# A change to a kernel

A Trainium2 kernel in Tile. Each change is traced through the code before it is run; then its result is given, and at the end why.

## The inputs

From the reference program:

~~~python
D_MODEL = 1024
BATCH = 1
SEQ = 1024
DEPTH = 1
CHUNK = 64
W_LRU = D_MODEL
LRU_HEADS = 16
LRU_HEAD_DIM = W_LRU // LRU_HEADS
CONV_WIDTH = 4
LRU_C = 8.0
W_POOL = D_MODEL
POOL_WINDOWS = (2, 4, 8, 16)
POOL_GROUPS = len(POOL_WINDOWS)
POOL_GROUP_DIM = W_POOL // POOL_GROUPS
LN_EPS = 1e-5
DEEPNORM_ALPHA = (2.0 * DEPTH) ** 0.25
DEEPNORM_BETA = (8.0 * DEPTH) ** -0.25
IN_WIDTH = 2 * W_LRU + 2 * W_POOL + 2 * D_MODEL
kernel_name = "hybrid_rglru_multiscale_pool_gated"
_drawn_inputs = setup_inputs
def setup_inputs(seed: int = 0) -> dict:
    key = jax.random.key(seed)
    ks = jax.random.split(key, 20)
    f32 = jnp.float32
    x = jax.random.normal(ks[0], (BATCH, SEQ, D_MODEL), f32)
    w_in = jax.random.normal(ks[1], (DEPTH, D_MODEL, IN_WIDTH), f32) * D_MODEL ** -0.5
    b_in = 0.01 * jax.random.normal(ks[2], (DEPTH, IN_WIDTH), f32)
    conv_w = jax.random.normal(ks[3], (DEPTH, CONV_WIDTH, W_LRU), f32) * CONV_WIDTH ** -0.5
    conv_b = 0.01 * jax.random.normal(ks[4], (DEPTH, W_LRU), f32)
    w_rgate = jax.random.normal(ks[5], (DEPTH, LRU_HEADS, LRU_HEAD_DIM, LRU_HEAD_DIM), f32) * LRU_HEAD_DIM ** -0.5
    b_rgate = 0.01 * jax.random.normal(ks[6], (DEPTH, W_LRU), f32)
    w_igate = jax.random.normal(ks[7], (DEPTH, LRU_HEADS, LRU_HEAD_DIM, LRU_HEAD_DIM), f32) * LRU_HEAD_DIM ** -0.5
    b_igate = 0.01 * jax.random.normal(ks[8], (DEPTH, W_LRU), f32)
    a_c = jax.random.uniform(ks[9], (DEPTH, W_LRU), f32, 0.9, 0.999)
    sig = a_c ** (1.0 / LRU_C)
    lru_lambda = jnp.log(sig) - jnp.log1p(-sig)
    w_pool = jax.random.normal(ks[10], (DEPTH, POOL_GROUPS, POOL_GROUP_DIM, POOL_GROUP_DIM), f32) * POOL_GROUP_DIM ** -0.5
    b_pool = 0.01 * jax.random.normal(ks[11], (DEPTH, W_POOL), f32)
    pool_scale = 1.0 + 0.1 * jax.random.normal(ks[12], (DEPTH, W_POOL), f32)
    w_proj_a = jax.random.normal(ks[13], (DEPTH, W_LRU, D_MODEL), f32) * (W_LRU ** -0.5 * DEEPNORM_BETA)
    w_proj_b = jax.random.normal(ks[14], (DEPTH, W_POOL, D_MODEL), f32) * (W_POOL ** -0.5 * DEEPNORM_BETA)
    w_out = jax.random.normal(ks[15], (DEPTH, D_MODEL, D_MODEL), f32) * (D_MODEL ** -0.5 * DEEPNORM_BETA)
    b_out = 0.01 * jax.random.normal(ks[16], (DEPTH, D_MODEL), f32)
    ln_gain = 1.0 + 0.02 * jax.random.normal(ks[17], (DEPTH, D_MODEL), f32)
    ln_bias = 0.02 * jax.random.normal(ks[18], (DEPTH, D_MODEL), f32)
    return {"x": x, "w_in": w_in, "b_in": b_in, "conv_w": conv_w, "conv_b": conv_b,
            "w_rgate": w_rgate, "b_rgate": b_rgate, "w_igate": w_igate, "b_igate": b_igate,
            "lru_lambda": lru_lambda, "w_pool": w_pool, "b_pool": b_pool, "pool_scale": pool_scale,
            "w_proj_a": w_proj_a, "w_proj_b": w_proj_b, "w_out": w_out, "b_out": b_out,
            "ln_gain": ln_gain, "ln_bias": ln_bias}
def setup_inputs(seed=0):
    import zlib
    import numpy as np
    out = dict(_drawn_inputs(seed))
    spreads = {}
    factors = {'b_in': 8.0,
     'conv_b': 8.0,
     'w_rgate': 2.686,
     'b_rgate': 200.0,
     'b_igate': 200.0,
     'b_pool': 8.0,
     'pool_scale': 6.966,
     'b_out': 6.838,
     'ln_gain': 23.812,
     'ln_bias': 24.028}
    for name, (base, spread) in spreads.items():
        noise = np.random.default_rng([zlib.crc32(name.encode()), seed]).standard_normal(out[name].shape)
        drawn = base * np.exp(spread * noise) if base else spread * noise
        out[name] = __import__('jax').numpy.asarray(drawn.astype(out[name].dtype))
    for name, factor in factors.items():
        out[name] = (out[name] * factor).astype(out[name].dtype)
    return out
~~~

## The kernel

This version passes the check below.

~~~python
from contextlib import ExitStack
import concourse.bass as bass
import concourse.tile as tile
from concourse import mybir
from concourse._compat import with_exitstack
F32 = mybir.dt.float32
F32R = mybir.dt.float32r
AF = mybir.ActivationFunctionType
ALU = mybir.AluOpType
P = 128
S = 1024
D = 1024
NK = D // P
H = 512
ALPHA = 2.0 ** 0.25
LRU_C = 8.0
EPS = 1e-5
WINDOWS = (2, 4, 8, 16)
PAD = 16
WARM = 8
NW = 14
NWORK = 10
FIRST = 100000
AHEAD = 500
C_BIN = 0
C_CONVB = 48
C_CONVW = 56
C_BR = 88
C_BI = 96
C_LAM = 104
C_BP = 112
C_PS = 120
NPC = 128
@with_exitstack
def layer_kernel(ctx: ExitStack, tc: tile.TileContext, xq, x, w_in, par, wg, w_pool, wpa, wpb, w_out, rows, out):
    nc = tc.nc
    def pool(name, bufs, space=None):
        kw = {} if space is None else {"space": space}
        return ctx.enter_context(tc.tile_pool(name=name, bufs=bufs, **kw))
    const = pool("const", 1)
    xpool = pool("xpool", 28)
    wpool = pool("wpool", NW)
    kpool = pool("kpool", NWORK)
    epool = pool("epool", 4)
    gpool = pool("gpool", 2)
    psum = pool("psum", 8, bass.MemoryType.PSUM)
    dram = pool("dram", 8, bass.MemoryType.DRAM)
    def xt(name, dt=F32R, shape=(P, 2, H)):
        return xpool.tile(list(shape), dt, tag="x", name=name)
    def wt(name, dt=F32R, shape=(P, 2, H)):
        return wpool.tile(list(shape), dt, tag="w", name=name)
    def kt(name, dt=F32, w=S):
        return kpool.tile([P, w], dt, tag="k", name=name)
    def et(name):
        return epool.tile([P, H], F32, tag="e", name=name)
    def bank(name):
        return psum.tile([P, H], F32, tag="ps", name=name)
    ctx.enter_context(tc.manual_schedule(engines={mybir.EngineType.PE, mybir.EngineType.Pool}))
    HALF = [slice(0, H), slice(H, S)]
    V, A = nc.vector, nc.scalar
    par_sb = const.tile([P, NPC], F32, name="par_sb")
    def pcol(base, c):
        return par_sb[:, base + c:base + c + 1]
    def split(raw, hi, lo):
        A.copy(hi, raw)
        V.tensor_tensor(lo, raw, hi.bitcast(F32), ALU.subtract)
    def passes(ps, w, m, first, last):
        (wh, wl), (mh, ml) = w, m
        for i, (a, b) in enumerate(((wh, mh), (wh, ml), (wl, mh))):
            nc.tensor.matmul(ps, a, b, start=first and i == 0, stop=last and i == 2, skip_group_check=True)
    KQ = 4
    class Weights:
        def __init__(self, name, w1, w2):
            self.name, self.out, self.tiles = name, {}, {}
            self.ra, self.rb = wt(f"ra_{name}", F32), wt(f"rb_{name}", F32)
            nc.sync.dma_start(self.ra, w1)
            nc.sync.dma_start(self.rb, w2)
        def pair(self, tag, js):
            hi, lo = self.tiles[tag] = wt(f"{tag}h_{self.name}"), wt(f"{tag}l_{self.name}")
            for i, j in enumerate(js):
                self.out[j] = (hi[:, i, :], lo[:, i, :])
            return hi, lo
        def split(self, tag, raw, js):
            split(raw, *self.pair(tag, js))
        def sums67(self):
            ra, rb = self.ra, self.rb
            self.p23, self.p14 = wt(f"p23_{self.name}", F32), wt(f"p14_{self.name}", F32)
            V.tensor_tensor(self.p14[:, 0, :], rb[:, 0, :], rb[:, 1, :], ALU.add)
            V.tensor_tensor(self.p23[:, 0, :], self.p14[:, 0, :], ra[:, 0, :], ALU.add)
            V.tensor_tensor(self.p23[:, 1, :], ra[:, 0, :], rb[:, 0, :], ALU.add)
        def sum53(self):
            V.tensor_tensor(self.p14[:, 1, :], self.p23[:, 0, :], self.ra[:, 1, :], ALU.add)
        def split4(self):
            hl = wt(f"wd_{self.name}")
            split(self.rb[:, 1, :], hl[:, 0, :], hl[:, 1, :])
            self.out[4] = (hl[:, 0, :], hl[:, 1, :])
        def step(self, js):
            if js == "12":
                self.split("wa", self.ra, (1, 2))
            elif js == "67":
                self.sums67()
                self.split("wb", self.p23, (6, 7))
            elif js == "53":
                self.sum53()
                self.split("wc", self.p14, (5, 3))
            else:
                self.split4()
    def product(ps, w, X, j, first, last):
        for q in range(KQ):
            sl = slice(q * P, (q + 1) * P)
            passes(ps, (w[j][0][:, sl], w[j][1][:, sl]), X[j][q], first and q == 0, last and q == KQ - 1)
    class Group:
        def __init__(self, name, w, X, *takes):
            self.name, self.w, self.X, self.takes = name, w, X, takes
        def mul(self, ps, j, first, last):
            product(ps, self.w, self.X, j, first, last)
        def copied(self, n, ps):
            t = et(f"{n}_{self.name}")
            with tc.high_priority(offset=FIRST):
                A.copy(t, ps)
            return t
        def take(self, i, *args):
            with tc.high_priority(offset=FIRST):
                self.takes[i](*args)
        def m1(self):
            self.a = bank(f"a_{self.name}")
            self.mul(self.a, 1, True, False)
            self.t1 = self.copied("m1", self.a)
        def m2(self):
            e = bank(f"e_{self.name}")
            self.mul(e, 2, True, True)
            self.take(0, e, self.t1)
        def m6(self):
            self.mul(self.a, 6, False, False)
            self.u2 = self.copied("u2", self.a)
        def m7(self):
            self.c = bank(f"c_{self.name}")
            self.mul(self.c, 7, True, False)
            self.t7 = self.copied("m7", self.c)
        def m5(self):
            self.mul(self.a, 5, False, False)
            self.take(3, self.a, self.t7)
        def m4(self):
            self.mul(self.c, 4, False, True)
            self.take(2, self.c, self.u2)
        def m3(self):
            self.mul(self.a, 3, False, True)
            self.take(1, self.a)
        def sums(self, between):
            self.m7()
            between()
            self.a = bank(f"a_{self.name}")
            self.mul(self.a, 6, True, False)
            self.u2 = self.copied("u2", self.a)
            self.m4()
            self.m5()
        def rest1(self):
            b = bank(f"b_{self.name}")
            self.mul(b, 1, True, True)
            self.t1 = self.copied("m1", b)
            with tc.high_priority(offset=FIRST):
                self.takes[4](self.t1)
        def rest3(self):
            self.mul(self.a, 3, False, True)
            self.take(1, self.a, self.t1)
    XA, ZA, XB, ZB, GA, GB = (8 * i for i in range(6))
    order = [("G", 0)]
    for c in range(6):
        order += [("A", c), ("G", c + 1)]
    order += [("A", 6), ("G", 7), ("A", 7)] + [("B", c) for c in range(NK)]
    def blocks_of(kind, c):
        if kind == "A":
            return XA + c, ZA + c
        if kind == "B":
            return XB + c, ZB + c
        sec = GA if c < 4 else GB
        return sec + c % 4, sec + c % 4 + 4
    def weights_steps(i):
        kind, c = order[i]
        n1, n2 = blocks_of(kind, c)
        return Weights(f"{kind}{c}", w_in[n1], w_in[n2])
    def load_group(i):
        with tc.high_priority(offset=AHEAD):
            w = weights_steps(i)
            for js in ("67", "53", "4", "12") if i >= len(order) - 2 else ("12", "67", "4", "53"):
                w.step(js)
        return w.out
    gw = {}
    def load_g(c):
        raw = gpool.tile([P, P], F32, tag="gr", name=f"gr{c}")
        hi = gpool.tile([P, P], F32R, tag="gh", name=f"gh{c}")
        lo = gpool.tile([P, P], F32R, tag="gl", name=f"gl{c}")
        nc.sync.dma_start(raw, wg[c])
        split(raw, hi, lo)
        gw[c] = hi, lo
    HEAD = [slice(0, 64), slice(64, 128)]
    LO, HI = HEAD
    sc_a = const.tile([P, 8], F32, name="sc_a")
    sc_t = const.tile([P, 8], F32, name="sc_t")
    nps = const.tile([P, 8], F32, name="nps")
    def both(t, m1):
        for sl in HALF:
            V.tensor_tensor(t[:, sl], t[:, sl], m1, ALU.add)
    y_d = {n: dram.tile([NK, P, S], F32, tag=f"y{n}", name=f"y{n}") for n in "ab"}
    def negative(c):
        return HALF[1 if c < KQ else 0]
    def store_y(n, c, y):
        nc.sync.dma_start(y_d[n][c], y)
    def summed(name, *terms):
        t = dram.tile([KQ, P, H], F32, tag=name, name=name)
        nc.gpsimd.dma_start(t, terms[0])
        for u in terms[1:]:
            add_to(t, u)
        return t
    def add_to(t, u):
        nc.gpsimd.dma_start(t, u, accum_op=ALU.add, max_dma_last_dim=2048)
    def weight_sums(n, w):
        a11, a12, a21, a22 = (w[KQ * i:KQ * i + KQ, :, KQ * k:KQ * k + KQ, :].rearrange("n p k m -> n p (k m)")
                              for i in range(2) for k in range(2))
        p1 = summed(f"p1{n}", a21, a22)
        p2 = summed(f"p2{n}", a11, p1)
        src["w", n] = {1: a11, 2: a12, 4: a22, 5: p1, 6: p2, 7: summed(f"p3{n}", a11, a21),
                       3: summed(f"p4{n}", a12, p2)}
    def input_sums1(n):
        b11, b12 = (y_d[n][0:KQ, :, sl] for sl in HALF)
        t1 = summed(f"t1{n}", b11, b12)
        src["x", n] = {1: b11, 5: t1, 7: summed(f"t3{n}", b12), 6: summed(f"t2{n}", t1), 4: summed(f"t4{n}", t1)}
    def input_sums2(n):
        b21, b22 = (y_d[n][KQ:, :, sl] for sl in HALF)
        for j in (6, 7, 4):
            add_to(src["x", n][j], b22)
        add_to(src["x", n][4], b21)
        src["x", n].update({2: b21, 3: b22})
    src = {}
    def a_outputs(c):
        xp, zt = kt(f"xp{c}", w=S + 3), kt(f"z{c}")
        V.memset(xp[:, 0:3], 0.0)
        def c11(ps, m1):
            V.scalar_tensor_tensor(xp[:, 3:3 + H], ps, pcol(C_BIN + XA, c), m1, ALU.add, ALU.add)
        def c12(ps, rest=None):
            if rest is None:
                A.activation(xp[:, 3 + H:], ps, AF.Identity, bias=pcol(C_BIN + XA, c))
            else:
                V.scalar_tensor_tensor(xp[:, 3 + H:], ps, pcol(C_BIN + XA, c), rest, ALU.add, ALU.add)
        def c21(ps, u2):
            V.tensor_tensor(zt[:, HALF[0]], ps, u2, ALU.add)
        def c22(ps, m7):
            V.tensor_tensor(zt[:, HALF[1]], ps, m7, ALU.add)
        def c2(m1):
            both(zt, m1)
        return (xp, zt), (c11, c12, c21, c22, c2)
    def a_front(c, xp, zt):
        xc = kt(f"xc{c}")
        V.tensor_scalar(xc, xp[:, 0:S], pcol(C_CONVW, 4 * c), pcol(C_CONVB, c), ALU.mult, ALU.add)
        for j in range(1, 4):
            V.scalar_tensor_tensor(xc, xp[:, j:j + S], pcol(C_CONVW, 4 * c + j), xc, ALU.mult, ALU.add)
        xh, xl = kt(f"xch{c}", F32R), kt(f"xcl{c}", F32R)
        split(xc, xh, xl)
        A.activation(zt, zt, AF.Silu, bias=pcol(C_BIN + ZA, c), scale=-1.0)
        return xc, xh, xl
    def a_gates(c, xc, xh, xl, sz):
        gh, gl = gw[c]
        if c + 1 < NK:
            load_g(c + 1)
        r, i = kt(f"r{c}"), kt(f"i{c}")
        for h in range(2):
            pg = [bank(f"ps_g{c}_{h}_{n}") for n in range(2)]
            for k, (w, m) in enumerate(((gh, xh), (gh, xl), (gl, xh))):
                for n in range(2):
                    nc.tensor.matmul(pg[n], w[HEAD[n], :], m[HEAD[n], HALF[h]], start=k == 0, stop=k == 2)
            for t, half, ps, s, cb in ((r, LO, pg[0], LO, C_BR), (r, HI, pg[1], HI, C_BR),
                                       (i, LO, pg[0], HI, C_BI), (i, HI, pg[1], LO, C_BI)):
                A.activation(t[half, HALF[h]], ps[s], AF.Sigmoid, bias=par_sb[s, cb + c:cb + c + 1])
        a = kt(f"a{c}")
        A.activation(a, r, AF.Exp, scale=sc_a[:, c:c + 1])
        t = r
        A.activation(t, r, AF.Tanh, scale=sc_t[:, c:c + 1])
        V.tensor_tensor(i, i, xc, ALU.mult)
        V.scalar_tensor_tensor(i, a, 1.0, i, ALU.add, ALU.mult)
        V.scalar_tensor_tensor(a, a, 1.0, t, ALU.add, ALU.mult)
        V.tensor_scalar(a, a, -1.0, 1.0, ALU.mult, ALU.add)
        A.activation(t, t, AF.Sqrt)
        V.tensor_tensor(i, i, t, ALU.mult)
        hs = t
        V.tensor_tensor_scan(hs, a, i, 0.0, ALU.mult, ALU.add)
        V.tensor_tensor(hs, hs, sz, ALU.mult)
        A.mul(hs[:, negative(c)], hs[:, negative(c)], -1.0)
        store_y("a", c, hs)
        if c == KQ - 1:
            input_sums1("a")
            weight_sums("a", wpa)
            weight_sums("b", wpb)
        elif c == NK - 1:
            input_sums2("a")
    sg_d = {sec: dram.tile([NK, P, S], F32, tag=f"sg{sec}", name=f"sg{sec}") for sec in (GA, GB)}
    def g_outputs(sec, d):
        t = [kt(f"sg{sec}_{d + 4 * i}") for i in range(2)]
        def done(i, h, src, scale):
            A.activation(t[i][:, HALF[h]], src, AF.Sigmoid, bias=pcol(C_BIN + sec, d + 4 * i), scale=scale)
        def c11(ps, m1):
            V.tensor_tensor(t[0][:, HALF[0]], ps, m1, ALU.add)
        def c12(ps, rest=None):
            if rest is not None:
                V.tensor_tensor(rest, ps, rest, ALU.add)
                ps = rest
            done(0, 1, ps, 1.0)
        def c21(ps, u2):
            V.tensor_tensor(t[1][:, HALF[0]], ps, u2, ALU.add)
        def c22(ps, m7):
            V.tensor_tensor(t[1][:, HALF[1]], ps, m7, ALU.add)
        def store(i):
            nc.sync.dma_start(sg_d[sec][d + 4 * i], t[i])
        def finish():
            done(0, 0, t[0][:, HALF[0]], 1.0)
            store(0)
            A.activation(t[1], t[1], AF.Sigmoid, bias=pcol(C_BIN + sec, d + 4), scale=-1.0)
            store(1)
        def plain(i, ps):
            for h in range(2):
                done(i, h, ps[h], 1.0)
            store(i)
        def c2(m1):
            both(t[1], m1)
        finish.plain = plain
        return finish, (c11, c12, c21, c22, c2)
    rcnt = const.tile([P, PAD], F32, name="rcnt")
    for t in range(PAD):
        nc.gpsimd.memset(rcnt[:, t:t + 1], 1.0 / (t + 1))
    mixed = [None] * NK
    szb = [None] * NK
    def b_outputs(c):
        xp, zt = kt(f"xbp{c}", w=S + PAD), kt(f"zb{c}")
        V.memset(xp[:, 0:PAD], 0.0)
        def c11(ps, m1):
            V.scalar_tensor_tensor(xp[:, PAD:PAD + H], ps, pcol(C_BIN + XB, c), m1, ALU.add, ALU.add)
        def c12(ps, rest=None):
            if rest is None:
                A.activation(xp[:, PAD + H:], ps, AF.Identity, bias=pcol(C_BIN + XB, c))
            else:
                V.scalar_tensor_tensor(xp[:, PAD + H:], ps, pcol(C_BIN + XB, c), rest, ALU.add, ALU.add)
        def c21(ps, u2):
            V.tensor_tensor(zt[:, HALF[0]], ps, u2, ALU.add)
        def c22(ps, m7):
            V.tensor_tensor(zt[:, HALF[1]], ps, m7, ALU.add)
        def c2(m1):
            both(zt, m1)
        return (xp, zt), (c11, c12, c21, c22, c2)
    def b_front(c, xp, zt):
        win = WINDOWS[c // 2]
        cur, step, lo = xp, 1, 0
        n = 0
        while step < win:
            nxt = kt(f"sum{n}_{c}", w=S + PAD)
            lo += step
            V.tensor_tensor(nxt[:, lo:], cur[:, lo:], cur[:, lo - step:S + PAD - step], ALU.add)
            cur, step, n = nxt, step * 2, n + 1
        m = cur[:, PAD:]
        e = win - 1
        V.tensor_tensor(m[:, 0:e], m[:, 0:e], rcnt[:, 0:e], ALU.mult)
        V.tensor_tensor(m[:, 0:e], m[:, 0:e], xp[:, PAD:PAD + e], ALU.subtract)
        V.scalar_tensor_tensor(m[:, e:], m[:, e:], 1.0 / win, xp[:, PAD + e:], ALU.mult, ALU.subtract)
        mh, ml = kt(f"mixh{c}", F32R), kt(f"mixl{c}", F32R)
        split(m, mh, ml)
        mixed[c] = (mh, ml)
        A.activation(zt, zt, AF.Silu, bias=pcol(C_BIN + ZB, c), scale=-1.0)
        szb[c] = zt
    wp = {}
    def load_wp(g):
        raw = epool.tile([P, 2, 2 * P], F32, tag="e", name=f"wpr{g}")
        hl = wt(f"wp{g}")
        nc.sync.dma_start(raw, w_pool[g].rearrange("(k p) d -> p k d", p=P))
        r2 = raw.rearrange("p k d -> p (k d)")
        split(r2, hl[:, 0, :], hl[:, 1, :])
        wp[g] = hl
    def b_pool(g):
        hl = wp[g]
        for m in range(2):
            c = 2 * g + m
            y = szb[c]
            for h in range(2):
                ps = bank(f"ps_pool{c}_{h}")
                for k in range(2):
                    sl = slice(k * 2 * P + m * P, k * 2 * P + (m + 1) * P)
                    mh, ml = mixed[2 * g + k]
                    passes(ps, (hl[:, 0, sl], hl[:, 1, sl]), (mh[:, HALF[h]], ml[:, HALF[h]]), k == 0, k == 1)
                V.scalar_tensor_tensor(y[:, HALF[h]], ps, pcol(C_BP, c), y[:, HALF[h]], ALU.add, ALU.mult)
            for sl in HALF:
                A.mul(y[:, sl], y[:, sl], nps[:, c:c + 1] if sl == negative(c) else pcol(C_PS, c))
            store_y("b", c, y)
        if g == 1:
            input_sums1("b")
    begin = ctx.enter_context(ExitStack())
    begin.enter_context(tc.manual_schedule(engines={mybir.EngineType.DVE, mybir.EngineType.Activation}))
    begin.enter_context(tc.high_priority(offset=FIRST))
    warm = kt("warm", F32R, H)
    V.memset(warm.bitcast(F32), 0.0)
    psw = bank("ps_warm")
    for i in range(WARM):
        nc.tensor.matmul(psw, warm[:, 0:P], warm, start=True, stop=True)
    first = blocks_of(*order[0])
    wr, wh, wl = [[f(f"{t}{n}") for n in range(2)] for t, f in
                  (("w0r", lambda n: wt(n, F32)), ("w0h", wt), ("w0l", wt))]
    xr = [[kt(f"xr{q}_{i}", F32) for i in range(2)] for q in range(KQ)]
    x13 = [[xt(f"x13{t}{q}") for t in "hl"] for q in range(KQ)]
    x2 = [xt(f"x2_{q}") for q in range(KQ)]
    xb = [xt(f"xb_{q}") for q in range(KQ)]
    def w0_part(t, n, a, b):
        return t[n].rearrange("p h (k m) -> p h k m", m=P)[:, :, a:b, :]
    def dma_w0(n, a, b):
        nc.sync.dma_start(w0_part(wr, n, a, b), w_in[first[n]].rearrange("p (h k) m -> p h k m", h=2)[:, :, a:b, :])
    def split_w0(n, a, b):
        split(*(w0_part(t, n, a, b) for t in (wr, wh, wl)))
    def dma_x(q, i, sl=slice(0, S)):
        nc.sync.dma_start(xr[q][i][:, sl], xq[q, i][:, sl])
    def quarter(q, kh, h):
        if kh == h:
            return x13[q][0][:, kh, :], x13[q][1][:, kh, :]
        t = x2[q] if kh else xb[q]
        return t[:, 0, :], t[:, 1, :]
    raws = {(0, 0): (0, 0), (1, 1): (0, 1), (0, 1): (1, 0), (1, 0): (1, 1)}
    def split_x(q, kh, h):
        i, p = raws[kh, h]
        split(xr[q][i][:, HALF[p]], *quarter(q, kh, h))
    ps0 = [[bank(f"ps_s{n}_{h}") for h in range(2)] for n in range(2)]
    def mm0(q, kh, h, n):
        sl = slice(q * P, (q + 1) * P)
        passes(ps0[n][h], (wh[n][:, kh, sl], wl[n][:, kh, sl]), quarter(q, kh, h),
               q == 0 and kh == h, q == KQ - 1 and kh != h)
    dma_w0(0, 0, 1)
    dma_x(0, 0, HALF[0])
    dma_w0(1, 0, 1)
    dma_x(0, 0, HALF[1])
    dma_x(0, 1, HALF[0])
    dma_x(0, 1, HALF[1])
    dma_w0(0, 1, KQ)
    dma_x(1, 0)
    dma_w0(1, 1, KQ)
    dma_x(1, 1)
    for q in range(2, KQ):
        dma_x(q, 0)
        dma_x(q, 1)
    nc.sync.dma_start(par_sb, par)
    X = {j: [None] * KQ for j in range(1, 8)}
    t13, t24 = [None] * KQ, [None] * KQ
    for q in range(KQ):
        X[1][q], X[2][q], X[3][q] = quarter(q, 0, 0), quarter(q, 1, 0), quarter(q, 1, 1)
    x57 = [[xt(f"x57{t}{q}") for t in "hl"] for q in range(KQ)]
    x64 = [[xt(f"x64{t}{q}") for t in "hl"] for q in range(KQ)]
    for q in range(KQ):
        for i, (a, b) in enumerate(((5, 6), (7, 4))):
            X[a][q] = (x57[q][0][:, i, :], x57[q][1][:, i, :])
            X[b][q] = (x64[q][0][:, i, :], x64[q][1][:, i, :])
    def hi(raw, t):
        A.copy(t, raw)
    def lo(raw, t, u):
        V.tensor_tensor(u, raw, t.bitcast(F32), ALU.subtract)
    def sum57(q):
        t13[q] = xt(f"t13_{q}", F32)
        r = xr[q][0].rearrange("p (i s) -> p i s", i=2)
        V.tensor_tensor(t13[q], r, xr[q][1][:, HALF[0]].unsqueeze(1).to_broadcast((P, 2, H)), ALU.subtract)
    def hi57(q):
        hi(t13[q], x57[q][0])
    def lo57(q):
        lo(t13[q], *x57[q])
    def sum6(q):
        t24[q] = wt(f"t24_{q}", F32)
        V.scalar_tensor_tensor(t24[q][:, 0, :], t13[q][:, 0, :], -1.0, xr[q][0][:, HALF[1]], ALU.mult, ALU.subtract)
    def sum4(q):
        V.scalar_tensor_tensor(t24[q][:, 1, :], t24[q][:, 0, :], -1.0, xr[q][1][:, HALF[1]], ALU.mult, ALU.subtract)
    def hi64(q, i):
        hi(t24[q][:, i, :], x64[q][0][:, i, :])
    def lo64(q, i):
        lo(t24[q][:, i, :], *(t[:, i, :] for t in x64[q]))
    def parts(q, between=None):
        r = xr[q][0].rearrange("p (i s) -> p i s", i=2)
        todo = [(r, *x13[q])] + [(xr[q][raws[p][0]][:, HALF[raws[p][1]]], *quarter(q, *p)) for p in ((0, 1), (1, 0))]
        if between is not None:
            split(*todo.pop(0))
            between()
        for raw, t, u in todo:
            hi(raw, t)
        for raw, t, u in todo:
            lo(raw, t, u)
        for kh, h in ((0, 0), (1, 1), (0, 1), (1, 0)):
            for n in range(2):
                mm0(q, kh, h, n)
    def each(f, qs, *a):
        for q in qs:
            f(q, *a)
    split_w0(0, 0, 1)
    for kh, h in ((0, 0), (1, 1), (0, 1), (1, 0)):
        split_x(0, kh, h)
        mm0(0, kh, h, 0)
        if kh == h == 0:
            split_w0(1, 0, 1)
        mm0(0, kh, h, 1)
    split_w0(0, 1, KQ)
    parts(1, lambda: split_w0(1, 1, KQ))
    w = weights_steps(1)
    lower, upper = (0, 1), (2, 3)
    each(sum57, lower)
    parts(2)
    each(hi57, lower)
    each(lo57, lower)
    parts(3)
    hi(w.ra, w.pair("wa", (1, 2))[0])
    each(sum57, upper)
    lo(w.ra, *w.tiles["wa"])
    w.sums67()
    w.sum53()
    each(hi57, upper)
    each(lo57, upper)
    w.split("wc", w.p14, (5, 3))
    w.split("wb", w.p23, (6, 7))
    each(sum6, lower)
    each(sum6, upper)
    outs = g_outputs(GA, 0)[0]
    tiles0, takes0 = a_outputs(0)
    g = Group("A0", w.out, X, *takes0)
    f5 = bank("f_A0")
    each(hi64, lower, 0)
    g.m1()
    g.m2()
    outs.plain(0, ps0[0])
    g.mul(f5, 5, True, False)
    t5 = g.copied("m5", f5)
    outs.plain(1, ps0[1])
    each(lo64, lower, 0)
    w.split4()
    g.m7()
    g.mul(f5, 3, False, True)
    each(hi64, upper, 0)
    each(lo64, upper, 0)
    V.tensor_tensor(t5, t5, g.t7, ALU.add)
    each(sum4, lower)
    each(hi64, lower, 1)
    each(lo64, lower, 1)
    each(sum4, upper)
    g.m6()
    each(hi64, upper, 1)
    each(lo64, upper, 1)
    g.take(1, f5, g.u2)
    g.take(3, g.a, t5)
    g.m4()
    begin.close()
    lam = par_sb[:, C_LAM:C_LAM + 8]
    sp = const.tile([P, 8], F32, name="sp")
    y = const.tile([P, 8], F32, name="sp_y")
    z = const.tile([P, 8], F32, name="sp_z")
    z2 = const.tile([P, 8], F32, name="sp_z2")
    acc = const.tile([P, 8], F32, name="sp_acc")
    nl = const.tile([P, 8], F32, name="sp_nl")
    nc.vector.tensor_scalar(nl, lam, -1.0, None, ALU.mult)
    nc.vector.tensor_tensor(y, lam, nl, ALU.min)
    nc.scalar.activation(y, y, AF.Exp)
    nc.vector.tensor_scalar(z, y, 2.0, None, ALU.add)
    nc.vector.reciprocal(z, z)
    nc.vector.tensor_tensor(z, z, y, ALU.mult)
    nc.vector.tensor_tensor(z2, z, z, ALU.mult)
    nc.vector.memset(acc, 2.0 / 19.0)
    for n in range(17, 0, -2):
        nc.vector.tensor_tensor(acc, acc, z2, ALU.mult)
        nc.vector.tensor_scalar(acc, acc, 2.0 / n, None, ALU.add)
    nc.vector.tensor_tensor(acc, acc, z, ALU.mult)
    nc.vector.scalar_tensor_tensor(sp, nl, 0.0, acc, ALU.max, ALU.add)
    nc.vector.tensor_scalar(nps, par_sb[:, C_PS:C_PS + 8], -1.0, None, ALU.mult)
    nc.vector.tensor_scalar(sc_a, sp, -LRU_C, None, ALU.mult)
    nc.vector.tensor_scalar(sc_t, sp, 0.5 * LRU_C, None, ALU.mult)
    load_g(0)
    prev_m3 = prev_end = None
    due, last, ends, W = {}, [], [], {}
    for i in range(1, len(order)):
        kind, c = order[i]
        if i + 1 < len(order):
            W[i + 1] = load_group(i + 1)
        if kind == "B" and c % 2 == 1:
            load_wp(c // 2)
        if i == 1:
            tiles = tiles0
        elif kind == "A":
            tiles, takes = a_outputs(c)
        elif kind == "B":
            tiles, takes = b_outputs(c)
        else:
            finish, takes = g_outputs(GA if c < 4 else GB, c % 4)
        if i > 1:
            g = Group(f"{kind}{c}", W.pop(i), X, *takes)
        def between():
            for f in due.pop(i, []):
                f()
            if prev_m3:
                prev_m3()
            if prev_end:
                prev_end()
        if i == 1:
            prev_m3 = None
        elif i >= len(order) - 2:
            g.sums(between)
            prev_m3 = None
            last.append(g)
        else:
            g.m1()
            g.m7()
            between()
            g.m6()
            g.m2()
            g.m4()
            g.m5()
            if kind == "B" and order[i - 1][0] == "A":
                for f in due.pop(i + 1, []):
                    f()
            prev_m3 = g.m3
        if kind == "A":
            def prev_end(c=c, tiles=tiles, i=i):
                front = a_front(c, *tiles)
                due.setdefault(i + 2, []).append(lambda: a_gates(c, *front, tiles[1]))
        elif kind == "B":
            def prev_end(c=c, tiles=tiles, i=i):
                b_front(c, *tiles)
                if c % 2 == 1:
                    due.setdefault(i + 2, []).append(lambda: b_pool(c // 2))
        else:
            prev_end = finish
        if i >= len(order) - 2:
            ends.append(prev_end)
            prev_end = None
    merge = ctx.enter_context(ExitStack())
    merge.enter_context(tc.manual_schedule(engines={mybir.EngineType.DVE, mybir.EngineType.Activation, mybir.EngineType.SP}))
    merge.enter_context(tc.high_priority(offset=FIRST))
    steps = [(n, j) for n in "ab" for j in (1, 2, 6, 7, 5, 4, 3)]
    ops, sgs = {}, {}
    def load(i):
        if i >= len(steps):
            return
        n, j = steps[i]
        ops[i] = []
        for t in "xw":
            for k in range(2):
                raw = wt(f"{t}{n}{j}r{k}", F32)
                nc.sync.dma_start(raw, src[t, n][j][2 * k:2 * k + 2].rearrange("g p c -> p g c"))
                ops[i].append((raw,))
    def cast(i, k):
        if i >= len(steps):
            return
        raw, = ops[i][k]
        high, low = ops[i][k] = [xt(f"o{p}{i}_{k}") for p in "hl"]
        if k >= 2 and steps[i][1] in (2, 6):
            A.mul(high, raw, -1.0)
            V.scalar_tensor_tensor(low, raw, -1.0, high.bitcast(F32), ALU.mult, ALU.subtract)
        else:
            split(raw, high, low)
    DONE = {2: (0, 0), 5: (KQ, 1), 4: (KQ, 0), 3: (0, 1)}
    def load_sg(i):
        if i >= len(steps) or steps[i][1] not in DONE:
            return
        n, j = steps[i]
        d, h = DONE[j]
        sgs[i] = []
        for k in range(2):
            t = xt(f"sgl{n}{j}_{k}", F32)
            nc.sync.dma_start(t, sg_d[GA if n == "a" else GB][d + 2 * k:d + 2 * k + 2, :, HALF[h]].rearrange("g p c -> p g c"))
            sgs[i] += [t[:, 0, :], t[:, 1, :]]
    sums, mh, ml = {}, {}, {}
    HOMES = {2: (kt, kt), 5: (kt, xt), 4: (xt, wt), 3: (xt, xt)}
    def of(t, d, h):
        return t[d // 2, h][:, d % 2, :]
    def split_m(j, d, h):
        if d % 2 == 0:
            for k, t in enumerate((mh, ml)):
                f = HOMES[j][k]
                t[d // 2, h] = f(f"m{k}{d}{h}", F32R) if f is not kt else f(f"m{k}{d}{h}", F32R).rearrange("p (g s) -> p g s", g=2)
        sign = 1.0 if d < KQ else -1.0
        A.mul(of(mh, d, h), of(sums, d, h), sign)
        V.scalar_tensor_tensor(of(ml, d, h), of(sums, d, h), sign, of(mh, d, h).bitcast(F32), ALU.mult, ALU.subtract)
    wo = {}
    def load_wo(e, k):
        raw = et(f"wor{e}_{k}")
        nc.sync.dma_start(raw, w_out[k * P:(k + 1) * P, e * H:(e + 1) * H])
        hl = wt(f"wo{e}_{k}") if e == 0 else xt(f"wo{e}_{k}")
        split(raw, hl[:, 0, :], hl[:, 1, :])
        wo[e, k] = (hl[:, 0, :], hl[:, 1, :])
    load(0)
    load(1)
    parts6 = [getattr(g, f) for f in ("rest1", "m2", "rest3") for g in last]
    for k, f in enumerate(parts6):
        f()
        if k >= 2:
            cast(0, k - 2)
    ends[0]()
    banks, later = {}, []
    def flush():
        while later:
            later.pop(0)()
    for i, (n, j) in enumerate(steps):
        load_sg(i + 1)
        load(i + 2)
        if (n, j) == ("a", 7):
            b_pool(3)
            input_sums2("b")
        if j == 1:
            a, c, m1, um = [[None] * KQ for _ in range(4)]
        X_, W_ = ([(hi_[:, k, :], lo_[:, k, :]) for hi_, lo_ in ops[i][o:o + 2] for k in range(2)] for o in (0, 2))
        for g in range(KQ):
            if j == 1:
                a[g] = bank(f"pa_{n}{g}")
            elif j == 7:
                c[g] = bank(f"pc_{n}{g}")
            ps = a[g] if j in (1, 6, 5, 3) else c[g] if j != 2 else bank(f"pe_{n}{g}")
            for q in range(KQ):
                sl = slice(q * P, (q + 1) * P)
                passes(ps, (W_[g][0][:, sl], W_[g][1][:, sl]), X_[q],
                       j in (1, 2, 7) and q == 0, j in (2, 4, 3) and q == KQ - 1)
            cast(i + 1, g)
            if j == 1:
                m1[g] = et(f"m1_{n}{g}")
                A.copy(m1[g], ps)
            elif j == 6:
                um[g] = kt(f"um_{n}{g}")
                A.copy(um[g][:, HALF[0]], ps)
            elif j == 7:
                A.copy(um[g][:, HALF[1]], ps)
            if j in DONE:
                d, h = DONE[j]
                d += g
                if j == 3:
                    t, u = ps, et(f"c12_{n}{g}") if n == "b" else None
                else:
                    t = u = m1[g] if j == 2 else um[g][:, HALF[h]]
                    V.tensor_tensor(t, ps, t, ALU.add)
                if n == "a":
                    if d % 2 == 0:
                        sums[d // 2, h] = xt(f"m{d}{h}", F32)
                    V.tensor_tensor(of(sums, d, h), t, sgs[i][g], ALU.mult)
                else:
                    V.tensor_tensor(u, t, sgs[i][g], ALU.mult)
                    if j == 3:
                        V.tensor_tensor(of(sums, d, h), of(sums, d, h), u, ALU.add)
                        split_m(j, d, h)
                    else:
                        add_to(of(sums, d, h), u)
                        flush()
                        later.append(lambda j=j, d=d, h=h: split_m(j, d, h))
            if n == "b" and j in (6, 7):
                load_wo(0, (0 if j == 6 else KQ) + g)
        if n == "a" and j == 1:
            ends[1]()
        if n == "b" and j == 3:
            flush()
    merge.close()
    for k in range(NK):
        load_wo(1, k)
    rb = []
    for i in range(3):
        t = xt(f"row{i}", F32, (P, S))
        nc.sync.dma_start(t, rows[i:i + 1, :].to_broadcast((P, D)))
        rb.append(t)
    b_row, g_row, be_row = rb
    zt, stats = [], []
    for s in range(NK):
        t = xt(f"z{s}", F32, (P, S))
        nc.sync.dma_start(t, x[s * P:(s + 1) * P, :])
        V.scalar_tensor_tensor(t, t, ALPHA, b_row, ALU.mult, ALU.add)
        zt.append(t)
        stats.append(const.tile([P, 4 if s == NK - 1 else 2, 6], F32, name=f"stats{s}"))
    eps = const.tile([P, 1], F32, name="eps")
    nc.gpsimd.memset(eps, EPS)
    def o_mm(ps, s, e, ks, sl=slice(0, H)):
        for k in ks:
            wh, wl = (w[:, sl] for w in wo[e, k])
            h, c = divmod(s * P, H)
            a, b = (of(t, k, h)[:, c:c + P] for t in (mh, ml))
            for i, (l, r) in enumerate(((a, wh), (a, wl), (b, wh))):
                nc.tensor.matmul(ps, l, r, start=(k == 0 and i == 0), stop=(k == NK - 1 and i == 2))
    def o_evac(ps, s, lo, hi):
        w = D // stats[s].shape[1]
        nc.vector.tensor_tensor(zt[s][:, lo:hi], ps, zt[s][:, lo:hi], ALU.add)
        for c in range(lo, hi, w):
            nc.vector.bn_stats(stats[s][:, c // w, :], zt[s][:, c:c + w])
    def o_norm(s):
        mv = const.tile([P, 2], F32, name=f"mv{s}")
        sd = const.tile([P, 1], F32, name=f"sd{s}")
        nc.vector.bn_aggr(mv, stats[s])
        nc.scalar.activation(sd, mv[:, 1:2], AF.Sqrt, bias=eps)
        sls = [slice(e * H, (e + 1) * H) for e in range(2)]
        for sl in sls:
            nc.vector.scalar_tensor_tensor(zt[s][:, sl], zt[s][:, sl], mv[:, 0:1], g_row[:, sl], ALU.subtract, ALU.mult)
        nc.vector.reciprocal(sd, sd)
        for sl in sls:
            nc.vector.scalar_tensor_tensor(zt[s][:, sl], zt[s][:, sl], sd, be_row[:, sl], ALU.mult, ALU.add)
            nc.sync.dma_start(out[s * P:(s + 1) * P, sl], zt[s][:, sl])
    for s in range(NK):
        ps = bank(f"ps_o{s}_0")
        o_mm(ps, s, 0, range(NK))
        o_evac(ps, s, 0, H)
    for s in range(NK - 1):
        ps = bank(f"ps_o{s}_1")
        o_mm(ps, s, 1, range(NK))
        o_evac(ps, s, H, D)
        o_norm(s)
    s = NK - 1
    for w in (slice(0, H // 2), slice(H // 2, H)):
        ps = bank(f"ps_o{s}_1_{w.start}")[:, 0:H // 2]
        o_mm(ps, s, 1, range(NK), w)
        o_evac(ps, s, H + w.start, H + w.stop)
    o_norm(s)
def kernel(x, w_in, b_in, conv_w, conv_b, w_rgate, b_rgate, w_igate, b_igate, lru_lambda, w_pool, b_pool,
           pool_scale, w_proj_a, w_proj_b, w_out, b_out, ln_gain, ln_bias):
    import numpy as np
    import concourse.bacc as bacc
    from concourse.bass_utils import run_bass_kernel_spmd
    f = np.float32
    x2 = np.asarray(x)[0]
    def blocks(w):
        w = np.asarray(w)
        return np.ascontiguousarray(w.reshape(NK, P, -1, P).transpose(2, 1, 0, 3))
    def cols(v):
        return np.asarray(v).reshape(-1, P).T
    par = np.zeros((P, NPC), f)
    par[:, C_BIN:C_BIN + 48] = cols(b_in[0])
    par[:, C_CONVB:C_CONVB + 8] = cols(conv_b[0])
    par[:, C_CONVW:C_CONVW + 32] = np.asarray(conv_w[0]).reshape(4, NK, P).transpose(2, 1, 0).reshape(P, 32)
    par[:, C_BR:C_BR + 8] = cols(b_rgate[0])
    par[:, C_BI:C_BI + 8] = np.roll(cols(b_igate[0]), 64, axis=0)
    par[:, C_LAM:C_LAM + 8] = cols(lru_lambda[0])
    par[:, C_BP:C_BP + 8] = cols(b_pool[0])
    par[:, C_PS:C_PS + 8] = cols(pool_scale[0])
    wr, wi = (np.asarray(w[0]).reshape(NK, 2, 64, 64) for w in (w_rgate, w_igate))
    wg = np.ascontiguousarray(np.concatenate(
        [np.concatenate([wr[:, 0], wi[:, 0]], axis=2), np.concatenate([wi[:, 1], wr[:, 1]], axis=2)], axis=1))
    rows = np.stack([np.asarray(b_out[0]), np.asarray(ln_gain[0]), np.asarray(ln_bias[0])])
    xt = x2.T.reshape(2, 4, P, 2, H)
    xq = np.stack([np.stack([xt[0, :, :, 0], xt[1, :, :, 1]], axis=2), np.stack([xt[0, :, :, 1], xt[1, :, :, 0]], axis=2)], axis=1)
    arrays = {
        "xq": np.ascontiguousarray(xq).reshape(4, 2, P, S),
        "x": np.ascontiguousarray(x2),
        "w_in": blocks(w_in[0]),
        "par": par,
        "wg": wg,
        "w_pool": np.ascontiguousarray(w_pool[0]),
        "wpa": blocks(w_proj_a[0]),
        "wpb": blocks(w_proj_b[0]),
        "w_out": np.ascontiguousarray(w_out[0]),
        "rows": rows,
    }
    nc = bacc.Bacc("TRN2", target_bir_lowering=False, num_devices=1, dynamic_dma_scratch_size=2048)
    args = [nc.dram_tensor(f"in_{n}", a.shape, mybir.dt.from_np(a.dtype), kind="ExternalInput").ap()
            for n, a in arrays.items()]
    o = nc.dram_tensor("out_0", (S, D), F32, kind="ExternalOutput")
    with tile.TileContext(nc) as tc:
        layer_kernel(tc, *args, o.ap())
    r = run_bass_kernel_spmd(nc, [{f"in_{n}": a for n, a in arrays.items()}], core_ids=[0])
    return r.results[0]["out_0"].reshape(1, S, D)
~~~

## The check

Each version is built for the chip and then run in the instruction-level simulator with its race detector on. The run must end, and the outputs must be finite and agree with the reference within bounds. A version can fail by a data race, a semaphore race, a deadlock, NaN or inf, wrong values, a read of memory that it has not written, or a refusal by the build. The simulator fills memory that was never written with NaN and refuses most reads of bytes that still belong to an earlier tile. Tile gives a tile its slot at its first write; tiles of one tag take their slots in the order in which the code first writes them, while other ready work may be reordered; a deadlock over slots is found when the kernel is built. The race detector takes semaphore waits and drains, with what follows from them, as order. Queue order serves between TensorE's matmuls and transposes, except in the row-tile case below; on another engine it does not order a compute instruction's write after an earlier compute instruction's read, whatever the distance. It also counts as data races, when nothing orders them, two engines on one PSUM bank and 32-partition quadrant, reads included; two matmuls from different row tiles of one tiling mode into one bank and quadrant; and two Pool instructions in which different Q7 cores both read or both write the same 16 partitions, the cores being counted from each operand's start partition. A wait on an engine's compute instruction covers its earlier compute instructions. Most reads of SBUF or PSUM bytes last written under another tensor's name are refused, padding included.

## Change 1, to the kernel above

~~~diff
--- before.py
+++ after.py
@@ -359,6 +359,8 @@
         V.tensor_tensor(m[:, 0:e], m[:, 0:e], rcnt[:, 0:e], ALU.mult)
         V.tensor_tensor(m[:, 0:e], m[:, 0:e], xp[:, PAD:PAD + e], ALU.subtract)
         V.scalar_tensor_tensor(m[:, e:], m[:, e:], 1.0 / win, xp[:, PAD + e:], ALU.mult, ALU.subtract)
+        return m
+    def b_front2(c, m, zt):
         mh, ml = kt(f"mixh{c}", F32R), kt(f"mixl{c}", F32R)
         split(m, mh, ml)
         mixed[c] = (mh, ml)
@@ -616,13 +618,13 @@
                 due.setdefault(i + 2, []).append(lambda: a_gates(c, *front, tiles[1]))
         elif kind == "B":
             def prev_end(c=c, tiles=tiles, i=i):
-                b_front(c, *tiles)
+                b_front2(c, b_front(c, *tiles), tiles[1])
                 if c % 2 == 1:
                     due.setdefault(i + 2, []).append(lambda: b_pool(c // 2))
         else:
             prev_end = finish
         if i >= len(order) - 2:
-            ends.append(prev_end)
+            ends.append((c, *tiles))
             prev_end = None
     merge = ctx.enter_context(ExitStack())
     merge.enter_context(tc.manual_schedule(engines={mybir.EngineType.DVE, mybir.EngineType.Activation, mybir.EngineType.SP}))
@@ -686,15 +688,14 @@
         f()
         if k >= 2:
             cast(0, k - 2)
-    ends[0]()
-    banks, later = {}, []
+    later = []
     def flush():
         while later:
             later.pop(0)()
     for i, (n, j) in enumerate(steps):
         load_sg(i + 1)
         load(i + 2)
-        if (n, j) == ("a", 7):
+        if (n, j) == ("a", 4):
             b_pool(3)
             input_sums2("b")
         if j == 1:
@@ -711,6 +712,12 @@
                 passes(ps, (W_[g][0][:, sl], W_[g][1][:, sl]), X_[q],
                        j in (1, 2, 7) and q == 0, j in (2, 4, 3) and q == KQ - 1)
             cast(i + 1, g)
+            if n == "a" and j in (6, 7):
+                c_, xp_, zt_ = ends[0 if j == 6 else 1]
+                if g == 0:
+                    m_ = b_front(c_, xp_, zt_)
+                elif g == 3:
+                    b_front2(c_, m_, zt_)
             if j == 1:
                 m1[g] = et(f"m1_{n}{g}")
                 A.copy(m1[g], ps)
@@ -742,8 +749,6 @@
                         later.append(lambda j=j, d=d, h=h: split_m(j, d, h))
             if n == "b" and j in (6, 7):
                 load_wo(0, (0 if j == 6 else KQ) + g)
-        if n == "a" and j == 1:
-            ends[1]()
         if n == "b" and j == 3:
             flush()
     merge.close()
~~~

### Trace

1. The diff, hunk by hunk.
- `b_front` now ends with `return m`. The tail (`mixh`/`mixl` tiles, `split`, `mixed[c]`, Silu on `zt`, `szb[c]`) becomes `b_front2(c, m, zt)`. Pool tag "k".
- The loop's `prev_end` for B calls both halves in sequence. For the last two groups, B6 and B7, `ends` now holds `(c, *tiles)` instead of a closure.
- `ends[0]()` before the steps is removed, and the unused name `banks` goes with it.
- `b_pool(3)` and `input_sums2("b")` move from step ("a", 7) to step ("a", 4). This touches PSUM tag "ps", tag "k" and the DRAM sums.
- In steps a6 and a7, `b_front` is called at g == 0 and `b_front2` at g == 3, for B6 and B7 in turn.
- `ends[1]()` after step a1 is removed.

2. Names first. `ends` entries unpack as `c_, xp_, zt_`, since `b_outputs` returns `(xp, zt)` as tiles. `m_` is set at g == 0 and read at g == 3 of the same step, so it is always the right one. `ends` is filled for the two last i only, in the order B6, B7. The other B groups call `b_front2(c, b_front(c, *tiles), tiles[1])`, which emits the old instructions in the old order. Nothing is unbound here.

3. Were the removed `prev_end` side effects lost? The old closure, for odd c, also appended `b_pool(c // 2)` to `due[i + 2]`. For c = 7 that index is past the loop's end and was never popped, so nothing is lost. `b_pool(3)` is called by hand in the steps.

4. Does `b_pool(3)` find `mixed[6]`, `mixed[7]`, `szb[6]` and `szb[7]`? The steps run 1, 2, 6, 7, 5, 4, 3. B6's half ends in a6 and B7's in a7, both before a4. In code order, yes.

5. Does moving `input_sums2("b")` to a4 come too late for its reader? Loads run two steps ahead: `load(i + 2)` in a4 (i = 5) loads step 7, which is b1, and it precedes the `b_pool(3)` call in that trip. The b1 sources are `src["x","b"][1]`, which is b11 and set by `input_sums1`. Step 8 (b2) is loaded in trip i = 6 and needs key 2, which `input_sums2` sets in trip 5. The keys exist in time.

6. Now the "k" slots: `kpool = pool("kpool", NWORK)` with NWORK = 10, every `kt` tile taking one slot whatever its width. Entering the steps, `b_pool(2)` has been issued in B7's `between`, so the B4 and B5 tiles can be released. What remains is xbp6, zb6, xbp7 and zb7, four slots. Steps a1 and a2 write no "k" tile: `m1` comes from `et`.

7. Step a6. At g = 0, `b_front(6)` runs with win = WINDOWS[3] = 16, so steps 1, 2, 4, 8 and four tiles sum0_6 to sum3_6. Each addition reads one and writes the next, so two sums live together: 4 + 2 = 6. After the last `scalar_tensor_tensor`, xbp6 is finished with, leaving zb6, xbp7, zb7, sum3_6. Then `um[g] = kt(f"um_{n}{g}")` is first written by `A.copy` for g = 0, 1, 2: seven. At g = 3, `b_front2` writes mixh6 and mixl6: nine, then sum3_6 is released: eight. um_a3 makes nine.

8. The nine, at the end of a6: xbp7, zb7, zb6, mixh6, mixl6, um_a0, um_a1, um_a2, um_a3.

9. Step a7, g = 0: `b_front(7)`. sum0_7 takes the tenth slot. The next instruction is `V.tensor_tensor(nxt[:, lo:], cur[:, lo:], cur[:, lo - step:S + PAD - step], ALU.add)` with cur = sum0_7 and nxt = sum1_7. It needs an eleventh slot while its own input holds the tenth. xbp7 is also still held: it is read at the end of `b_front(7)`.

10. Can any of the other nine be released first?
- zb6, mixh6 and mixl6 are last read in `b_pool(3)` and its store. That is issued at a4, and its matmuls also need `mixed[7]`, which comes from this chain.
- zb7 is written by Silu in a7 at g = 3 and read in `b_pool(3)`.
- The um tiles get `A.copy(um[g][:, HALF[1]], ps)` in a7, then are read on VectorE by `V.tensor_tensor(t, ps, t, ALU.add)` and the product with `sgs` in a5 (HALF[1]) and a4 (HALF[0]).

All of those VectorE reads come after sum1_7 in the code.

11. Could the scheduler bring a um read forward? `merge` enters `tc.manual_schedule` for DVE, Activation and SP, and PE and Pool are already in one, so these engines keep the code's order. VectorE would stand at sum1_7 and never reach the um reads. The wait closes on itself.

12. Does the same count let the old version through? There, both fronts were finished before a6: zb6, mixh6, mixl6, zb7, mixh7, mixl7 are six, and the four um tiles make exactly ten. `b_pool(3)` at a7 then releases six. During `ends[1]()` no um tile existed, so the peak was seven. The constant 10 fits the old order exactly.

13. PSUM at the new place of `b_pool(3)`: `psum` has 8 bufs. At the start of a4, `a[0..3]` still await step 3 (j in (6, 5, 3) accumulate into them) and `c[0..3]` await step 4 itself. That is all eight banks, and `bank("ps_pool6_0")` would be a ninth. Its matmuls stand before a4's own on the TensorE queue, and the `c` banks are only released after a4's evacuation. This is a second cycle. In the old place, at a7's start, only the four `a` banks were held, the `pe` banks being released once VectorE had read them.

14. Other risks: the moved Silu and splits use tracked tiles and the same operand types as before, and no new PSUM operand reaches Pool. They do not change the result.

15. Weighing. Two slot cycles are certain on the printed order: tag "k" at sum1_7 in step a7 (eleven tiles for ten slots), met first, and tag "ps" at `b_pool(3)` in a4 (nine banks for eight). No data can go wrong before that, because a cycle over slots is found when the kernel is built. The forecast is a deadlock.

Verdict before the run: it deadlocks (chance of passing: 3 in 100).

### Result

The version deadlocked.

~~~text
DeadlockException: Deadlock detected!
Tile sum1_7_4336 (needed by I-4337, InstTensorTensor from kernel.py::355) is waiting for a slot of tag 'k' of pool 'kpool' (bufs=10); all of that tag's slots are held by mixh6_4298, mixl6_4299, sum0_7_4334, um_a0_4244, um_a1_4262, um_a2_4280, um_a3_4303, xbp7_3816, zb6_3726, zb7_3817.
If the tiles on a line above must be live at the same time, raise bufs= for their tag or give some of them another tag.
  line 854, in kernel: with tile.TileContext(nc) as tc:
~~~

## Why change 1 failed

Another version passed the same check. Against the failing version:

~~~diff
--- before.py
+++ after.py
@@ -629,7 +629,8 @@
     merge = ctx.enter_context(ExitStack())
     merge.enter_context(tc.manual_schedule(engines={mybir.EngineType.DVE, mybir.EngineType.Activation, mybir.EngineType.SP}))
     merge.enter_context(tc.high_priority(offset=FIRST))
-    steps = [(n, j) for n in "ab" for j in (1, 2, 6, 7, 5, 4, 3)]
+    steps = [("a", j) for j in (1, 2, 6, 5, 3, 7, 4)] + [("b", j) for j in (1, 2, 6, 7, 5, 4, 3)]
+    KEEP = {"a": {6: 0, 5: 1}, "b": {6: 0, 7: 1}}
     ops, sgs = {}, {}
     def load(i):
         if i >= len(steps):
@@ -651,12 +652,13 @@
             V.scalar_tensor_tensor(low, raw, -1.0, high.bitcast(F32), ALU.mult, ALU.subtract)
         else:
             split(raw, high, low)
-    DONE = {2: (0, 0), 5: (KQ, 1), 4: (KQ, 0), 3: (0, 1)}
+    DONE = {("a", 2): (0, 0), ("a", 7): (KQ, 1), ("a", 4): (KQ, 0), ("a", 3): (0, 1),
+            ("b", 2): (0, 0), ("b", 5): (KQ, 1), ("b", 4): (KQ, 0), ("b", 3): (0, 1)}
     def load_sg(i):
-        if i >= len(steps) or steps[i][1] not in DONE:
+        if i >= len(steps) or steps[i] not in DONE:
             return
         n, j = steps[i]
-        d, h = DONE[j]
+        d, h = DONE[n, j]
         sgs[i] = []
         for k in range(2):
             t = xt(f"sgl{n}{j}_{k}", F32)
@@ -695,7 +697,7 @@
     for i, (n, j) in enumerate(steps):
         load_sg(i + 1)
         load(i + 2)
-        if (n, j) == ("a", 4):
+        if (n, j) == ("a", 7):
             b_pool(3)
             input_sums2("b")
         if j == 1:
@@ -712,7 +714,7 @@
                 passes(ps, (W_[g][0][:, sl], W_[g][1][:, sl]), X_[q],
                        j in (1, 2, 7) and q == 0, j in (2, 4, 3) and q == KQ - 1)
             cast(i + 1, g)
-            if n == "a" and j in (6, 7):
+            if n == "a" and j in (6, 5):
                 c_, xp_, zt_ = ends[0 if j == 6 else 1]
                 if g == 0:
                     m_ = b_front(c_, xp_, zt_)
@@ -721,13 +723,12 @@
             if j == 1:
                 m1[g] = et(f"m1_{n}{g}")
                 A.copy(m1[g], ps)
-            elif j == 6:
-                um[g] = kt(f"um_{n}{g}")
-                A.copy(um[g][:, HALF[0]], ps)
-            elif j == 7:
-                A.copy(um[g][:, HALF[1]], ps)
-            if j in DONE:
-                d, h = DONE[j]
+            elif j in KEEP[n]:
+                if j == 6:
+                    um[g] = wt(f"um_{n}{g}", F32, (P, S)) if n == "a" else kt(f"um_{n}{g}")
+                A.copy(um[g][:, HALF[KEEP[n][j]]], ps)
+            if (n, j) in DONE:
+                d, h = DONE[n, j]
                 d += g
                 if j == 3:
                     t, u = ps, et(f"c12_{n}{g}") if n == "b" else None
~~~

The message reports a slot cycle on tag `k`, pool `kpool` (`bufs=10`). The change moved B6's half into step a6 and B7's into step a7, while `um[g] = kt(f"um_{n}{g}")` still takes four slots of that tag in a6.

When `b_front(7)` starts, nine are held: `zb6`, `mixh6`, `mixl6`, `xbp7`, `zb7` and the four um tiles. `sum0_7` takes the tenth. `V.tensor_tensor(nxt[:, lo:], cur[:, lo:], ...)` then writes `sum1_7` while reading `sum0_7`, so an eleventh is needed. The um tiles wait for VectorE reads in a5 and a4, the B6 tiles for `b_pool(3)` in a4. All of that stands behind `sum1_7` in the code. The rule is that tiles of one tag are first written in code order, and the message lists exactly these ten holders.

In the first kernel the same lines were safe because both fronts ended before a6: six B tiles plus four um tiles made ten.

The repair takes the `a` um tiles from `wt(f"um_{n}{g}", F32, (P, S))`, which removes four holders. With the front at `j in (6, 5)`, B7's peak on `k` is seven. That cures the cycle. The order `(1, 2, 6, 5, 3, 7, 4)` with `b_pool(3)` back at a7 also finishes the `a` banks before the pool matmuls and before the `c` banks begin.

On a chip. The build stops while the instructions are being ordered, so no program exists and nothing reaches a chip.

The trace in hindsight. The forecast was right. Step 9, built on the count of step 8, decided it, and the ten names of the message equal its nine plus `sum0_7`. Step 11 rests on a reading of `manual_schedule` that is not printed; the cycle reported fits it, but the rule on first writes within a tag does not by itself keep the um reads behind `sum1_7`. Step 13's second cycle recounts as eight banks held (`a[0..3]`, `c[0..3]`) and a ninth asked for. No run shows it, since the build stopped at `k` first, and the passing version does not have it: there `b_pool(3)` comes after a3 and before any `c` bank. The result leaves step 14 untested in the simulator.

To carry over. When work that writes tiles of a shared tag is moved later among other users of that tag, list every holder at the new place and check that one can be released by instructions that are not kept behind the next first write, by what they depend on or by an engine's fixed order. Do the same count for PSUM banks held by open accumulations.
